# A change to a kernel

A Trainium2 kernel in Tile. Each change is traced through the code before it is run; then its result is given, and at the end why.

## The inputs

From the reference program:

~~~python
D_MODEL = 1024
BATCH = 1
SEQ = 1024
DEPTH = 1
D_MIX = D_MODEL
D_A = D_MIX // 2
D_B = D_MIX - D_A
N_HEADS_A = 4
HEAD_DIM_A = D_A // N_HEADS_A
CHUNK = 128
N_GROUPS_B = 4
GROUP_DIM_B = D_B // N_GROUPS_B
D_IN = 3 * D_A + 2 * D_B
EPS = 1e-6
kernel_name = "hybrid_gmlp_fnet_encoder_layer"
_first_inputs = setup_inputs
_narrow_inputs = setup_inputs
_drawn_inputs = setup_inputs
def setup_inputs(seed: int = 0) -> dict:
    key = jax.random.key(seed)
    ks = jax.random.split(key, 16)
    f32 = jnp.float32
    x = jax.random.normal(ks[0], (BATCH, SEQ, D_MODEL), f32)
    pre_g = 1.0 + 0.02 * jax.random.normal(ks[1], (DEPTH, D_MODEL), f32)
    post_g = 1.0 + 0.02 * jax.random.normal(ks[2], (DEPTH, D_MODEL), f32)
    w_in = jax.random.normal(ks[3], (DEPTH, D_MODEL, D_IN), f32) * D_MODEL ** -0.5
    ln_g = 1.0 + 0.02 * jax.random.normal(ks[4], (DEPTH, D_A), f32)
    ln_b = 0.02 * jax.random.normal(ks[5], (DEPTH, D_A), f32)
    w_s = jax.random.normal(ks[6], (DEPTH, N_HEADS_A, CHUNK, CHUNK), f32) * CHUNK ** -0.5
    b_s = 0.02 * jax.random.normal(ks[7], (DEPTH, N_HEADS_A, CHUNK), f32)
    w_f = jax.random.normal(ks[8], (DEPTH, N_GROUPS_B, GROUP_DIM_B, GROUP_DIM_B), f32) * GROUP_DIM_B ** -0.5
    b_f = 0.02 * jax.random.normal(ks[9], (DEPTH, N_GROUPS_B, GROUP_DIM_B), f32)
    w_out = jax.random.normal(ks[10], (DEPTH, D_MIX, D_MODEL), f32) * D_MIX ** -0.5
    return {"x": x, "pre_g": pre_g, "post_g": post_g, "w_in": w_in,
            "ln_g": ln_g, "ln_b": ln_b, "w_s": w_s, "b_s": b_s,
            "w_f": w_f, "b_f": b_f, "w_out": w_out}
def setup_inputs(seed=0):
    import zlib
    import numpy as np
    out = dict(_first_inputs(seed))
    spreads = {}
    factors = {}
    for name, (base, spread) in spreads.items():
        noise = np.random.default_rng([zlib.crc32(name.encode()), seed]).standard_normal(out[name].shape)
        drawn = base * np.exp(spread * noise) if base else spread * noise
        out[name] = __import__('jax').numpy.asarray(drawn.astype(out[name].dtype))
    for name, factor in factors.items():
        out[name] = (out[name] * factor).astype(out[name].dtype)
    return out
def setup_inputs(seed=0):
    out = dict(_narrow_inputs(seed))
    wider = {'post_g': 4.42, 'ln_g': 7.21, 'ln_b': 6.11, 'b_s': 6.78, 'b_f': 4.28}
    for name, times in wider.items():
        mean = out[name].mean()
        out[name] = (mean + times * (out[name] - mean)).astype(out[name].dtype)
    return out
def setup_inputs(seed=0):
    import zlib
    import numpy as np
    out = dict(_drawn_inputs(seed))
    spreads = {}
    factors = {}
    for name, (base, spread) in spreads.items():
        noise = np.random.default_rng([zlib.crc32(name.encode()), seed]).standard_normal(out[name].shape)
        drawn = base * np.exp(spread * noise) if base else spread * noise
        out[name] = __import__('jax').numpy.asarray(drawn.astype(out[name].dtype))
    for name, factor in factors.items():
        out[name] = (out[name] * factor).astype(out[name].dtype)
    return out
~~~

## The kernel

This version passes the check below.

~~~python
from contextlib import ExitStack
import concourse.bass as bass
import concourse.tile as tile
from concourse import mybir
from concourse.masks import make_identity
from concourse._compat import with_exitstack
F32 = mybir.dt.float32
F32R = mybir.dt.float32r
AF = mybir.ActivationFunctionType
ALU = mybir.AluOpType
PE = mybir.EngineType.PE
P = 128
S = 1024
D = 1024
KT = D // P
EPS = 1e-6
WARM = 9
RSQRT2 = 0.7071067811865476
@with_exitstack
def encoder_layer_kernel(
    ctx: ExitStack,
    tc: tile.TileContext,
    xT: bass.AP,
    x: bass.AP,
    w_nat: bass.AP,
    w_fea: bass.AP,
    w_out: bass.AP,
    w_sT: bass.AP,
    w_f: bass.AP,
    vec: bass.AP,
    b_s: bass.AP,
    post_g: bass.AP,
    dft: bass.AP,
    out: bass.AP,
):
    nc = tc.nc
    big = ctx.enter_context(tc.tile_pool(name="big", bufs=1))
    con = ctx.enter_context(tc.tile_pool(name="con", bufs=1))
    sm = ctx.enter_context(tc.tile_pool(name="sm", bufs=4))
    ps = ctx.enter_context(tc.tile_pool(name="ps", bufs=8, space=bass.MemoryType.PSUM))
    NS = 40
    def slot(name, shape=(P, 1024), dt=F32):
        return big.tile(list(shape), dt, tag="S", name=name, bufs=NS)
    def raw_slot(name):
        return big.tile([P, 1024], F32, tag="raw", name=name, bufs=4)
    def bank(name):
        return ps.tile([P, 512], F32, tag="ps", name=name)
    def split(src, hi, lo, hi_on_act=True):
        if hi_on_act:
            nc.scalar.copy(hi, src)
        else:
            nc.vector.tensor_copy(hi, src)
        nc.vector.tensor_tensor(lo, src, hi.bitcast(F32), op=ALU.subtract)
    def mm3(o, lh, ll, rh, rl, start, stop):
        nc.tensor.matmul(o, lh, rh, start=start, stop=False)
        nc.tensor.matmul(o, lh, rl, start=False, stop=False)
        nc.tensor.matmul(o, ll, rh, start=False, stop=stop)
    xr0 = raw_slot("xr0")
    wv0 = raw_slot("wv0")
    vec_sb = con.tile([P, 20], F32, name="vec_sb")
    nc.sync.dma_start(xr0[:, 0:512], xT[0, :, 0:512])
    nc.sync.dma_start(wv0[:, 0:512], w_nat[1, 0])
    nc.gpsimd.dma_start(vec_sb, vec)
    nc.sync.dma_start(xr0[:, 512:1024], xT[0, :, 512:1024])
    pre_g, ln_g, b_f, ln_b = (vec_sb[:, a:b] for a, b in ((0, 8), (8, 12), (12, 16), (16, 20)))
    ones = con.tile([P, P], F32, name="ones")
    nc.vector.memset(ones, 1.0)
    ones_r = con.tile([P, P], F32R, name="ones_r")
    nc.scalar.copy(ones_r, ones)
    expo = con.tile([P, 8], F32, name="expo")
    nc.gpsimd.memset(expo, -0.5)
    eps = con.tile([P, 1], F32, name="eps")
    nc.gpsimd.memset(eps, EPS)
    ident = con.tile([P, P], F32, name="ident")
    make_identity(nc, ident)
    def rsqrt(dst, src):
        nc.gpsimd.tensor_tensor(dst, src, expo[:, 0:src.shape[1]], op=ALU.pow)
    pe_order = tc.manual_schedule(engines={PE})
    ctx.enter_context(pe_order)
    warm = bank("warm")
    for i in range(WARM):
        nc.tensor.matmul(warm[:, 0:P], ones, ones, start=True, stop=True)
    halves = [slice(0, 512), slice(512, 1024)]
    hh, hl, wv = [], [], []
    sq = slot("sq")
    for kt in range(KT):
        if kt == 0:
            xr = xr0
        else:
            xr = raw_slot(f"xr{kt}")
            nc.sync.dma_start(xr, xT[kt])
        if kt % 2 == 0:
            wr = wv0 if kt == 0 else raw_slot(f"wv{kt}")
            wv.append((slot(f"wvh{kt}", (P, 2, 512), F32R), slot(f"wvl{kt}", (P, 2, 512), F32R)))
        wrv = wr.rearrange("p (k n) -> p k n", k=2)[:, kt % 2]
        wh, wl = (t[:, kt % 2] for t in wv[-1])
        if kt > 0:
            nc.sync.dma_start(wrv, w_nat[1, kt])
        h = slot(f"hh{kt}", dt=F32R)
        l = slot(f"hl{kt}", dt=F32R)
        hh.append(h)
        hl.append(l)
        if kt == 0:
            split(wrv, wh, wl, hi_on_act=False)
        for sl in (halves if kt == 0 else [slice(0, 1024)]):
            nc.scalar.activation(h[:, sl], xr[:, sl], AF.Copy, scale=pre_g[:, kt:kt + 1])
            nc.vector.scalar_tensor_tensor(l[:, sl], xr[:, sl], pre_g[:, kt:kt + 1], h[:, sl].bitcast(F32), op0=ALU.mult, op1=ALU.subtract)
        if kt > 0:
            split(wrv, wh, wl)
        if kt == 0:
            nc.scalar.activation(sq, xr, AF.Square)
        else:
            sq1 = slot(f"sq{kt}")
            nc.scalar.activation(sq1, xr, AF.Square)
            nc.vector.tensor_tensor(sq, sq, sq1, op=ALU.add)
    sqh = slot("sqh", dt=F32R)
    sql = slot("sql", dt=F32R)
    split(sq, sqh, sql)
    def tok(t, t1):
        return t[:, t1::8]
    def chunk(t, c):
        return t[:, c * P:(c + 1) * P]
    def row_sum(o, hi, lo, sl):
        nc.tensor.matmul(o, ones_r, hi[:, sl], start=True, stop=False)
        nc.tensor.matmul(o, ones_r, lo[:, sl], start=False, stop=True)
    rcol = con.tile([P, 16], F32, name="rcol")
    msq = con.tile([P, 8], F32, name="msq")
    R = con.tile([P, S], F32, name="R")
    Rq = slot("Rq")
    def stat_rows(i):
        prow = bank(f"prow{i}")
        row_sum(prow, sqh, sql, halves[i])
        nc.scalar.copy(Rq[:, halves[i]], prow)
    def diagonal(o, t, scale):
        nc.vector.scalar_tensor_tensor(sm.tile([P, P], F32, name="junk", bufs=2), t, scale, ident, op0=ALU.mult, op1=ALU.mult, accum_out=o)
    def stat_finish():
        for i in range(8):
            diagonal(msq[:, i:i + 1], chunk(Rq, i), 1.0 / D)
        nc.vector.tensor_scalar_add(msq, msq, EPS)
        rsqrt(rcol[:, 0:8], msq)
    def rstd_row():
        nc.scalar.activation(R, Rq, AF.Sqrt, bias=eps, scale=1.0 / D)
        nc.vector.reciprocal(R, R)
        t = slot("newton")
        nc.vector.tensor_tensor(t, R, R, op=ALU.mult)
        nc.vector.scalar_tensor_tensor(t, Rq, D * EPS, t, op0=ALU.add, op1=ALU.mult)
        nc.vector.tensor_scalar(t, t, -0.5 / D, 1.5, op0=ALU.mult, op1=ALU.add)
        nc.vector.tensor_tensor(R, R, t, op=ALU.mult)
        for i in range(8):
            diagonal(rcol[:, 8 + i:9 + i], tok(R, i), 1.0)
    v = []
    def v_finish(c, pv):
        if c % 2 == 0:
            v.append(slot(f"v{c}", (P, 2, 512)))
        vt = v[-1][:, c % 2]
        nc.scalar.activation(vt, pv, AF.Gelu, scale=rcol[:, c:c + 1])
        st = sm.tile([P, 6], F32, name="st")
        nc.vector.bn_stats(st, vt)
        mv = sm.tile([P, 2], F32, name="mv")
        nc.vector.bn_aggr(mv, st)
        ve = sm.tile([P, 1], F32, name="ve")
        nc.vector.tensor_scalar_add(ve, mv[:, 1:2], EPS)
        rs = sm.tile([P, 1], F32, name="rs")
        rsqrt(rs, ve)
        nc.vector.tensor_scalar(vt, vt, mv[:, 0:1], rs, op0=ALU.subtract, op1=ALU.mult)
    def v_step(pv, c, kt):
        wh, wl = (t[:, kt % 2] for t in wv[kt // 2])
        mm3(pv, chunk(hh[kt], c), chunk(hl[kt], c), wh, wl, kt == 0, kt == KT - 1)
    def load_pair(src, name):
        wr = raw_slot(f"{name}r")
        nc.sync.dma_start(wr.rearrange("p (k n) -> p k n", k=2), src.rearrange("k p n -> p k n"))
        wh = slot(f"{name}h", (P, 2, 512), F32R)
        wl = slot(f"{name}l", (P, 2, 512), F32R)
        split(wr.rearrange("p (k n) -> p k n", k=2), wh, wl)
        return wh, wl
    ws_sb = con.tile([P, 512], F32, name="ws_sb")
    Tb = con.tile([P, 512], F32, name="Tb")
    cs_sb = con.tile([P, 2, P], F32, name="cs_sb")
    wf_sb = con.tile([P, 512], F32, name="wf_sb")
    def const_load():
        nc.sync.dma_start(ws_sb, w_sT)
        nc.sync.dma_start(Tb, b_s.broadcast_to([P, 512]))
        nc.sync.dma_start(cs_sb, dft[:, 1040:1296].rearrange("p (a b) -> p a b", a=2))
        nc.sync.dma_start(wf_sb, w_f)
    pvs = [bank(f"pv{c}") for c in range(7)]
    for cs in (range(4), range(4, 7)):
        for term in range(3):
            for c in cs:
                nc.tensor.matmul(pvs[c], chunk((hl if term == 2 else hh)[0], c), wv[0][term == 1][:, 0], start=term == 0, stop=False)
    for kt in range(1, KT):
        for c in range(7):
            v_step(pvs[c], c, kt)
            if kt == KT - 1:
                v_finish(c, pvs[c])
            if kt == 5 and c in (3, 6):
                stat_rows(c // 6)
        if kt == 5:
            stat_finish()
            wz = [load_pair(w_nat[0, 2 * i:2 * i + 2], f"wz{i}") for i in range(4)]
            const_load()
            rstd_row()
    pv = bank("pv7")
    for kt in range(KT):
        v_step(pv, 7, kt)
    v_finish(7, pv)
    def feature_load(f):
        wr = raw_slot(f"wf{f}r")
        nc.sync.dma_start(wr, w_fea[f])
        wh = slot(f"wf{f}h", dt=F32R)
        wl = slot(f"wf{f}l", dt=F32R)
        split(wr, wh, wl)
        return wh, wl
    wq = [feature_load(f) for f in range(2)]
    dft_sb = slot("dft_sb", (P, 1040))
    nc.sync.dma_start(dft_sb, dft[:, 0:1040])
    z = []
    def z_block(t1):
        pz = bank(f"pz{t1}")
        for kt in range(KT):
            wh, wl = (t[:, kt % 2] for t in wz[kt // 2])
            mm3(pz, tok(hh[kt], t1), tok(hl[kt], t1), wh, wl, kt == 0, kt == KT - 1)
        if t1 % 2 == 0:
            z.append(slot(f"z{t1}", (P, 2, 512)))
        nc.scalar.activation(z[-1][:, t1 % 2], pz, AF.Copy, scale=rcol[:, 8 + t1:9 + t1])
    Z = []
    def dft_group(g):
        H = slot(f"H{g}", (P, 8, 130))
        for j in range(4):
            ph = bank(f"ph{g}{j}")
            for i, t1 in enumerate((j, j + 4)):
                nc.tensor.matmul(ph[:, i * 130:(i + 1) * 130], z[t1 // 2][:, t1 % 2, g * P:(g + 1) * P], dft_sb[:, t1 * 130:(t1 + 1) * 130], start=i == 0, stop=i == 1, skip_group_check=True)
            nc.scalar.copy(H[:, j::4, :], ph[:, 0:260].rearrange("p (i n) -> p i n", i=2))
        T = slot(f"T{g}", (P, 8, 130))
        nc.vector.tensor_tensor(T[:, 4:8], H[:, 0:4], H[:, 4:8], op=ALU.add)
        nc.vector.tensor_tensor(H[:, 4:8], H[:, 0:4], H[:, 4:8], op=ALU.subtract)
        nc.vector.tensor_tensor(T[:, 0:2], T[:, 4:6], T[:, 6:8], op=ALU.add)
        nc.vector.tensor_tensor(T[:, 2:4], T[:, 4:6], T[:, 6:8], op=ALU.subtract)
        Zg = slot(f"Z{g}", (P, 2, 8, 65))
        def ri(t):
            return t.rearrange("p (r k) -> p r k", r=2)
        def zz(a, b):
            if a <= b:
                flat = Zg.rearrange("p r k n -> p (r k) n")
                return flat[:, a:a + 8 + (b - a) + 1:8 + (b - a), :]
            flat = Zg.rearrange("p r k n -> p (r k) n")
            return flat[:, a:b + 8 + 1:8 + b - a, :]
        def tt(o, a, b, op):
            nc.vector.tensor_tensor(o, a, b, op=op)
        c0, d0, c1, d1 = (ri(T[:, i]) for i in range(4))
        b0, b1, b2, b3 = (ri(H[:, 4 + i]) for i in range(4))
        p_, m_, ep, em = (ri(T[:, 4 + i]) for i in range(4))
        tt(zz(0, 0), c0, d0, ALU.add)
        tt(zz(4, 4), c0, d0, ALU.subtract)
        tt(zz(2, 6), c1, d1[:, ::-1], ALU.add)
        tt(zz(6, 2), c1, d1[:, ::-1], ALU.subtract)
        tt(p_, b1, b3, ALU.add)
        tt(m_, b1, b3, ALU.subtract)
        tt(ep, b0, b2[:, ::-1], ALU.add)
        tt(em, b0, b2[:, ::-1], ALU.subtract)
        np_, nm = c0, c1
        tt(np_, m_, p_[:, ::-1], ALU.add)
        tt(nm, m_, p_[:, ::-1], ALU.subtract)
        def stt(o, n, c, e):
            nc.vector.scalar_tensor_tensor(o, n, c, e, op0=ALU.mult, op1=ALU.add)
        stt(zz(1, 7), np_, RSQRT2, ep)
        stt(zz(5, 3), np_, -RSQRT2, ep)
        stt(zz(7, 1), nm, RSQRT2, em)
        stt(zz(3, 5), nm, -RSQRT2, em)
        Z.append(Zg)
    cw = {}
    def channel_dft():
        cwh = slot("cwh", (P, 2, 512), F32R)
        cwl = slot("cwl", (P, 2, 512), F32R)
        for i in range(2):
            pc = bank(f"pc{i}")
            mm3(pc, csh[:, i], csl[:, i], wfh, wfl, True, True)
            split(pc, cwh[:, i], cwl[:, i])
            cw[i] = (cwh[:, i], cwl[:, i])
    def gate_bias():
        pt = bank("pt")
        row_sum(pt, wss[:, 0], wss[:, 1], slice(0, 512))
        for hd in range(4):
            sl = slice(hd * P, (hd + 1) * P)
            nc.vector.scalar_tensor_tensor(Tb[:, sl], pt[:, sl], ln_b[:, hd:hd + 1], Tb[:, sl], op0=ALU.mult, op1=ALU.add)
    wss = slot("wss", (P, 2, 512), F32R)
    split(ws_sb, wss[:, 0], wss[:, 1])
    for t1 in range(8):
        z_block(t1)
        if t1 == 4:
            gate_bias()
    def feature_tile(f, epilogue, between=None):
        wh, wl = wq[f]
        for half, sl in enumerate(halves):
            pf = bank(f"pf{f}{half}")
            for kt in range(KT):
                ks = slice(kt * P, (kt + 1) * P)
                mm3(pf, wh[:, ks], wl[:, ks], hh[kt][:, sl], hl[kt][:, sl], kt == 0, kt == KT - 1)
            if between and half == 0:
                between()
            epilogue(half, sl, pf)
        if f + 2 < 12:
            wq.append(feature_load(f + 2))
    Bf = []
    def fourier_group(g):
        Bg = slot(f"B{g}", (P, 8, P))
        Bf.append(Bg)
        gs = slice(g * P, (g + 1) * P)
        zs = Z[g]
        for half in range(2):
            pp = bank(f"pp{g}{half}")
            pq = bank(f"pq{g}{half}")
            for o, r in ((pp, 0), (pq, 1)):
                zh, zl = (t[:, r, half * 4:half * 4 + 4, :] for t in zs)
                mm3(o[:, 0:260], cw[r][0][:, gs], cw[r][1][:, gs], zh, zl, True, True)
            pb = sm.tile([P, 4, 65], F32, name="pb", bufs=2)
            nc.scalar.activation(pb.rearrange("p k n -> p (k n)"), pp[:, 0:260], AF.Identity, bias=b_f[:, g:g + 1])
            qv = pq[:, 0:260].rearrange("p (k n) -> p k n", k=4)
            nc.vector.tensor_tensor(Bg[:, half * 4:half * 4 + 4, 0:65], pb, qv, op=ALU.add)
            lo = 4 - half * 4
            rev = Bg[:, lo:lo + 4, 127:64:-1][:, ::-1, :]
            nc.vector.tensor_tensor(rev, pb[:, :, 1:64], qv[:, :, 1:64], op=ALU.subtract)
    A = {}
    def gate_head(hd):
        A[hd] = slot(f"A{hd}")
        hs = slice(hd * P, (hd + 1) * P)
        tb = Tb[:, hs].unsqueeze(1).broadcast_to([P, 4, P])
        for half, sl in enumerate(halves):
            pg = bank(f"pg{hd}{half}")
            for i in range(4):
                c = half * 4 + i
                nc.tensor.matmul(pg[:, i * P:(i + 1) * P], v[c // 2][:, c % 2, hs], ws_sb[:, hs], start=i == 0, stop=i == 3, skip_group_check=True)
            nc.vector.scalar_tensor_tensor(A[hd][:, sl].rearrange("p (c n) -> p c n", c=4), pg.rearrange("p (c n) -> p c n", c=4), ln_g[:, hd:hd + 1], tb, op0=ALU.mult, op1=ALU.add)
    mh, ml = [], []
    def scaled(pf, sl, func):
        t = sm.tile([P, 512], F32, name="t", bufs=4)
        nc.vector.tensor_tensor(t, pf, R[:, sl], op=ALU.mult)
        nc.scalar.activation(t, t, func)
        return t
    def u_epilogue(f):
        def run(half, sl, pf):
            t = scaled(pf, sl, AF.Gelu)
            nc.vector.tensor_tensor(A[f][:, sl], A[f][:, sl], t, op=ALU.mult)
        return run
    def g_epilogue(f, src):
        m0 = slot(f"mh{f}", dt=F32R)
        m1 = slot(f"ml{f}", dt=F32R)
        mh.append(m0)
        ml.append(m1)
        def run(half, sl, pf):
            t = scaled(pf, sl, AF.Silu)
            nc.vector.tensor_tensor(t, t, src[:, sl], op=ALU.mult)
            split(t, m0[:, sl], m1[:, sl])
        return run
    for f in range(4):
        feature_tile(f, u_epilogue(f), lambda: gate_head(f))
        dft_group(f)
        if f == 1:
            wfs = slot("wfs", (P, 2, 512), F32R)
            css = slot("css", (P, 2, 2, P), F32R)
            wfh, wfl, csh, csl = wfs[:, 0], wfs[:, 1], css[:, 0], css[:, 1]
            split(wf_sb, wfh, wfl)
            split(cs_sb, csh, csl)
    channel_dft()
    for f in range(4, 8):
        zs = slot(f"Zh{f - 4}", (P, 2, 8, 65), F32R), slot(f"Zl{f - 4}", (P, 2, 8, 65), F32R)
        split(Z[f - 4], *zs)
        Z[f - 4] = zs
        feature_tile(f, g_epilogue(f - 4, A[f - 4]))
        fourier_group(f - 4)
    woh, wol = [[], []], [[], []]
    def out_load(half, i):
        wr = raw_slot(f"wo{half}{i}")
        wrv = wr.rearrange("p (k n) -> p k n", k=2)
        nc.sync.dma_start(wrv, w_out[2 * i:2 * i + 2, :, half * 512:(half + 1) * 512].rearrange("k p n -> p k n"))
        wh = slot(f"wo{half}{i}h", (P, 2, 512), F32R)
        wl = slot(f"wo{half}{i}l", (P, 2, 512), F32R)
        split(wrv, wh, wl)
        woh[half].append(wh)
        wol[half].append(wl)
    for f in range(8, 12):
        feature_tile(f, g_epilogue(f - 4, Bf[f - 8].rearrange("p k n -> p (k n)")))
        out_load(0, f - 8)
    for i in range(4):
        out_load(1, i)
    pg_sb = slot("pg_sb")
    nc.sync.dma_start(pg_sb, post_g.broadcast_to([P, D]))
    nc.vector.tensor_scalar_mul(pg_sb, pg_sb, float(D) ** 0.5)
    x_t = x.rearrange("(c p) d -> c p d", c=8)
    out_t = out.rearrange("(c p) d -> c p d", c=8)
    xin, yt, ssq = {}, {}, {}
    def x_load(i):
        xin[i] = raw_slot(f"x{i}")
        nc.sync.dma_start(xin[i], x_t[i])
    def y_part(i, j, lo, hi):
        w = hi - lo
        half, a = lo // 512, lo % 512
        py = bank(f"py{i}{j}")[:, 0:w]
        ss = slice(i * P, (i + 1) * P)
        for e in range(8):
            mm3(py, mh[e][:, ss], ml[e][:, ss], woh[half][e // 2][:, e % 2, a:a + w], wol[half][e // 2][:, e % 2, a:a + w], e == 0, e == 7)
        if j == 0:
            ssq[i] = sm.tile([P, 4], F32, name="ssq")
            yt[i] = slot(f"y{i}")
        jk = sm.tile([P, 512], F32, name="jk", bufs=2)
        nc.scalar.activation(jk[:, 0:w], py, AF.Square, accum_out=ssq[i][:, j:j + 1])
        return py
    def y_scale(i, py, lo, hi):
        nc.vector.tensor_tensor(yt[i][:, lo:hi], py, pg_sb[:, lo:hi], op=ALU.mult)
    def y_tile(i, parts, outs):
        n = len(parts)
        part = sm.tile([P, 1], F32, name="part")
        rs = sm.tile([P, 1], F32, name="rsy")
        for j, (lo, hi) in enumerate(parts):
            py = y_part(i, j, lo, hi)
            if j < n - 1:
                y_scale(i, py, lo, hi)
                prev = D * EPS if j == 0 else part
                nc.vector.tensor_scalar_add(part, ssq[i][:, j:j + 1], prev)
            yield
        nc.vector.tensor_tensor(part, ssq[i][:, n - 1:n], part, op=ALU.add)
        rsqrt(rs, part)
        y_scale(i, py, lo, hi)
        for lo, hi in outs:
            nc.vector.scalar_tensor_tensor(yt[i][:, lo:hi], yt[i][:, lo:hi], rs, xin[i][:, lo:hi], op0=ALU.mult, op1=ALU.add)
            nc.sync.dma_start(out_t[i][:, lo:hi], yt[i][:, lo:hi])
        yield
    parts = [(0, 512), (512, 1024)]
    for i in range(3):
        x_load(i)
    first = [y_tile(i, parts, [(0, D)]) for i in range(2)]
    for _ in range(3):
        for g in first:
            next(g)
    for i in range(2, 8):
        if i > 2:
            x_load(i)
        last = i == 7
        for _ in y_tile(i, [(0, 512), (512, 768), (768, 1024)] if last else parts, [(0, 384), (384, 768), (768, 1024)] if last else [(0, D)]):
            pass
def _dft_consts():
    import numpy as np
    t2, t1, k2 = np.arange(128)[:, None, None], np.arange(8)[None, :, None], np.arange(65)[None, None, :]
    a = 2 * np.pi * ((k2 * (8 * t2 + t1)) % 1024) / 1024
    m = np.stack([np.cos(a), -np.sin(a)], axis=2).reshape(128, 1040)
    c = np.arange(128)
    b = 2 * np.pi * ((c[:, None] * c[None, :]) % 128) / 128
    n = 1.0 / np.sqrt(1024.0 * 128.0)
    return np.concatenate([m, n * np.cos(b), n * np.sin(b)], axis=1).astype(np.float32)
def kernel(**inputs):
    import numpy as np
    import concourse.bacc as _bacc
    from concourse.bass_utils import run_bass_kernel_spmd as _run
    a = {k: np.asarray(v) for k, v in inputs.items()}
    x = a["x"][0]
    w = a["w_in"][0]
    u, v, ga, z, gb = (w[:, i * 512:(i + 1) * 512] for i in range(5))
    fea = np.concatenate([u, ga, gb], axis=1).reshape(8, 128, 12, 128).transpose(2, 1, 0, 3).reshape(12, 128, 1024)
    arrays = {
        "xT": x.T.reshape(8, 128, 1024),
        "x": x,
        "w_nat": np.stack([z.reshape(8, 128, 512), v.reshape(8, 128, 512)]),
        "w_fea": fea,
        "w_out": a["w_out"][0].reshape(8, 128, 1024),
        "w_sT": a["w_s"][0].transpose(2, 0, 1).reshape(128, 512),
        "w_f": a["w_f"][0].transpose(1, 0, 2).reshape(128, 512),
        "vec": np.concatenate([a["pre_g"].reshape(8, 128).T, a["ln_g"].reshape(4, 128).T, a["b_f"].reshape(4, 128).T, a["ln_b"].reshape(4, 128).T], axis=1),
        "b_s": a["b_s"].reshape(1, 512),
        "post_g": a["post_g"].reshape(1, 1024),
        "dft": _dft_consts(),
    }
    arrays = {f"in_{k}": np.ascontiguousarray(v) for k, v in arrays.items()}
    nc = _bacc.Bacc("TRN2", target_bir_lowering=False, num_devices=1)
    args = {k[3:]: nc.dram_tensor(k, v.shape, mybir.dt.from_np(v.dtype), kind="ExternalInput").ap() for k, v in arrays.items()}
    args["out"] = nc.dram_tensor("out_0", (S, D), F32, kind="ExternalOutput").ap()
    with tile.TileContext(nc) as tc:
        encoder_layer_kernel(tc, **args)
    r = _run(nc, [arrays], core_ids=[0])
    return r.results[0]["out_0"].reshape(1, S, D)
~~~

## The check

Each version is built for the chip and then run in the instruction-level simulator with its race detector on. The run must end, and the outputs must be finite and agree with the reference within bounds. A version can fail by a data race, a semaphore race, a deadlock, NaN or inf, wrong values, a read of memory that it has not written, or a refusal by the build. The simulator fills memory that was never written with NaN and refuses most reads of bytes that still belong to an earlier tile. Tile gives a tile its slot at its first write; tiles of one tag take their slots in the order in which the code first writes them, while other ready work may be reordered; a deadlock over slots is found when the kernel is built. The race detector takes semaphore waits and drains, with what follows from them, as order. Queue order serves between TensorE's matmuls and transposes, except in the row-tile case below; on another engine it does not order a compute instruction's write after an earlier compute instruction's read, whatever the distance. It also counts as data races, when nothing orders them, two engines on one PSUM bank and 32-partition quadrant, reads included; two matmuls from different row tiles of one tiling mode into one bank and quadrant; and two Pool instructions in which different Q7 cores both read or both write the same 16 partitions, the cores being counted from each operand's start partition. A wait on an engine's compute instruction covers its earlier compute instructions. Most reads of SBUF or PSUM bytes last written under another tensor's name are refused, padding included.

## Change 1, to the kernel above

~~~diff
--- before.py
+++ after.py
@@ -38,7 +38,7 @@
     con = ctx.enter_context(tc.tile_pool(name="con", bufs=1))
     sm = ctx.enter_context(tc.tile_pool(name="sm", bufs=4))
     ps = ctx.enter_context(tc.tile_pool(name="ps", bufs=8, space=bass.MemoryType.PSUM))
-    NS = 40
+    NS = 24
     def slot(name, shape=(P, 1024), dt=F32):
         return big.tile(list(shape), dt, tag="S", name=name, bufs=NS)
     def raw_slot(name):
@@ -81,7 +81,8 @@
     for i in range(WARM):
         nc.tensor.matmul(warm[:, 0:P], ones, ones, start=True, stop=True)
     halves = [slice(0, 512), slice(512, 1024)]
-    hh, hl, wv = [], [], []
+    hh, hl = (big.tile([P, KT, S], F32R, name=n) for n in ("hh", "hl"))
+    wv = []
     sq = slot("sq")
     for kt in range(KT):
         if kt == 0:
@@ -96,10 +97,7 @@
         wh, wl = (t[:, kt % 2] for t in wv[-1])
         if kt > 0:
             nc.sync.dma_start(wrv, w_nat[1, kt])
-        h = slot(f"hh{kt}", dt=F32R)
-        l = slot(f"hl{kt}", dt=F32R)
-        hh.append(h)
-        hl.append(l)
+        h, l = hh[:, kt], hl[:, kt]
         if kt == 0:
             split(wrv, wh, wl, hi_on_act=False)
         for sl in (halves if kt == 0 else [slice(0, 1024)]):
@@ -165,7 +163,7 @@
         nc.vector.tensor_scalar(vt, vt, mv[:, 0:1], rs, op0=ALU.subtract, op1=ALU.mult)
     def v_step(pv, c, kt):
         wh, wl = (t[:, kt % 2] for t in wv[kt // 2])
-        mm3(pv, chunk(hh[kt], c), chunk(hl[kt], c), wh, wl, kt == 0, kt == KT - 1)
+        mm3(pv, chunk(hh[:, kt], c), chunk(hl[:, kt], c), wh, wl, kt == 0, kt == KT - 1)
     def load_pair(src, name):
         wr = raw_slot(f"{name}r")
         nc.sync.dma_start(wr.rearrange("p (k n) -> p k n", k=2), src.rearrange("k p n -> p k n"))
@@ -186,7 +184,7 @@
     for cs in (range(4), range(4, 7)):
         for term in range(3):
             for c in cs:
-                nc.tensor.matmul(pvs[c], chunk((hl if term == 2 else hh)[0], c), wv[0][term == 1][:, 0], start=term == 0, stop=False)
+                nc.tensor.matmul(pvs[c], chunk((hl if term == 2 else hh)[:, 0], c), wv[0][term == 1][:, 0], start=term == 0, stop=False)
     for kt in range(1, KT):
         for c in range(7):
             v_step(pvs[c], c, kt)
@@ -214,11 +212,20 @@
     dft_sb = slot("dft_sb", (P, 1040))
     nc.sync.dma_start(dft_sb, dft[:, 0:1040])
     z = []
+    def z_gather(t1):
+        g = slot(f"zgh{t1}", (P, KT, P), F32R), slot(f"zgl{t1}", (P, KT, P), F32R)
+        for o, h in zip(g, (hh, hl)):
+            nc.vector.tensor_copy(o, h.bitcast(F32)[:, :, t1::8])
+        return g
+    zg = {0: z_gather(0)}
     def z_block(t1):
+        if t1 < 7:
+            zg[t1 + 1] = z_gather(t1 + 1)
+        gh, gl = zg[t1]
         pz = bank(f"pz{t1}")
         for kt in range(KT):
             wh, wl = (t[:, kt % 2] for t in wz[kt // 2])
-            mm3(pz, tok(hh[kt], t1), tok(hl[kt], t1), wh, wl, kt == 0, kt == KT - 1)
+            mm3(pz, gh[:, kt], gl[:, kt], wh, wl, kt == 0, kt == KT - 1)
         if t1 % 2 == 0:
             z.append(slot(f"z{t1}", (P, 2, 512)))
         nc.scalar.activation(z[-1][:, t1 % 2], pz, AF.Copy, scale=rcol[:, 8 + t1:9 + t1])
@@ -294,7 +301,7 @@
             pf = bank(f"pf{f}{half}")
             for kt in range(KT):
                 ks = slice(kt * P, (kt + 1) * P)
-                mm3(pf, wh[:, ks], wl[:, ks], hh[kt][:, sl], hl[kt][:, sl], kt == 0, kt == KT - 1)
+                mm3(pf, wh[:, ks], wl[:, ks], hh[:, kt, sl], hl[:, kt, sl], kt == 0, kt == KT - 1)
             if between and half == 0:
                 between()
             epilogue(half, sl, pf)
~~~

### Trace

1. The diff, hunk by hunk.
- `NS = 40` becomes `NS = 24`: ring of tag `S`, pool `big`.
- `hh`, `hl` become two tiles `[P, KT, S]` F32R, 32768 bytes per partition each, named "hh" and "hl".
- The `kt` loop takes `h, l = hh[:, kt], hl[:, kt]`; sixteen `S` tiles disappear.
- `v_step` and the first-`kt` matmuls index `[:, kt]` and `[:, 0]`.
- New `z_gather(t1)`: two `S` tiles `zgh`/`zgl`, `(P, KT, P)` F32R, written by VectorE `tensor_copy`; `z_block` reads them with a one-block prefetch.
- `feature_tile` reads `hh[:, kt, sl]` and `hl[:, kt, sl]`.

2. Space per partition. The widest `S` tile is `(P, 1040)` or `(P, 8, 130)`, 4160 bytes (130 × 32).
- `S`: 24 × 4160 = 99840. `hh` + `hl`: 65536. `raw`: 4 × 4096 = 16384.
- `con`: 96 + 512 + 512 + 32 + 32 + 512 + 64 + 32 + 4096 + 2048 + 2048 + 1024 + 2048 = 13056.
- `sm`: junk 1024; seven small tags (`st`, `mv`, `ve`, `rs`, `ssq`, `part`, `rsy`) at 4 × 32 = 896; `pb` 2 × 1056 = 2112; `t` 8192; `jk` 4096; sum 16320.
- Total 211136. The Trainium skill's SBUF page gives about 208 KiB usable, 212992. It fits, 1024 bytes smaller than before.

3. Could `hh` and `hl` share one slot, since both come from one generator expression? They carry different names, "hh" and "hl". The inline `sm.tile([P, P], F32, name="junk", bufs=2)` has no variable to take a tag from, so the name serves as the tag. Two tags, one slot each.

4. Are the new views legal and filled? `h[:, sl]` for `kt` writes row `kt` of `hh`, 1024 columns; `l` does the same in `hl`. `chunk(hh[:, kt], c)` is `[P, 128]` of that row. At kt = 0, 4 and 7 the writer is the ACT copy or DVE `scalar_tensor_tensor` of that trip, under the same tile name. `feature_tile` reads 512 columns of a written row. All shapes match the former ones.

5. `z_gather`: `h.bitcast(F32)[:, :, t1::8]` gives `[P, 8, 128]`, equal to `o`. Both operands are in SBUF and start at partition 0; the starts are multiples of 4 bytes. The output is F32R from an fp32 view, the form `split` uses in `nc.vector.tensor_copy(hi, src)`. The values are already rounded, so a copy keeps them. `gh[:, kt]` holds tokens `t1, t1+8, ...`, the order `tok` gave. All eight rows are written before the gather, because the call comes after the loading loop and Tile tracks the dependence. Values for `z` hold.

6. Slots up to the gathers. At kt = 5, eight `wv`, eight `wz`, `Rq` and `newton` make 18, `sqh`/`sql` being released by the `row_sum` matmuls already issued. With `v0..v6` and after `Rq`/`newton`, 20. After `pv7` the `wv` tiles go: `wz` 8, `v` 4, `wq` 4, `dft_sb`, `wss` = 18.

7. Does the prefetch overfill 24?
- Block 0: zg0 and zg1 give 22. The last reads of zg0 precede the write of `z0`, so the count falls to 20 and then 21.
- Block 4: gather 5 makes 18 + `z0`, `z2` + zg4, zg5 = 24. `z4` is written after block 4's matmuls, which release zg4.
- Block 5: gather 6 would make 18 + 3 + 4 = 25, but `wss` is last read by `gate_bias`, placed on PE after block 4 and before block 5. Its release does not need gather 6, so 24.
- Block 7: 17 + zg7 2 + four `z` = 23.
This stretch is tight and closes on `row_sum(pt, wss[:, 0], wss[:, 1], slice(0, 512))`.

8. Feature phase, f = 0..7. After block 7: `v` 4, `wq` 4, `dft_sb`, `z` 4 = 13. f = 0 adds `A0`, then `H0`, `T0`, `Z0` = 17, falling to 15. f = 1 peaks at 19 and leaves 19 with `wfs` and `css`. f = 2 peaks at 23 and leaves 21. f = 3 adds `A3` (22), drops four `v`, peaks at 21, and ends at 14 once `z` and `dft_sb` go. `cwh`/`cwl` replace `wfs`/`css`. Each of f = 4..7 nets +1; after f = 7 and the release of `cw`: `wq` 4, `mh`/`ml` 8, `Bf` 4 = 16.

9. f = 8..11. Each adds `mh`, `ml`, drops one `B`, then `out_load(0, ·)` adds two.
- After f = 8: 19. After f = 9: 22.
- f = 10: 24 at its `mh`/`ml`, then `B2` and the `wf10` pair go and two `wo` come: 23.
- f = 11: `mh7` takes slot 24 and `ml7` finds none. Is that a cycle? The `wf11` pair is released by half 1's matmuls, which do not read `ml7` and need only a PSUM bank whose reader `scaled` is free. No cycle.
- `out_load(0, 3)`: `mh`/`ml` 16 + `wo0` 6 + 2 = 24, `B3` being gone.

10. The next first write is `out_load(1, 0)`: `wh = slot(f"wo{half}{i}h", (P, 2, 512), F32R)`. All 24 slots hold `mh0..7`, `ml0..7` and the eight `wo0` tiles. Who releases any? `y_part` reads `mh[e][:, ss], ml[e][:, ss]` for every e in each token tile, through i = 7, and `woh[half][e // 2]` with half 0 through i = 7's first part. So no `mh`, `ml` or `wo0` tile is released before the PE has reached the last token tile.

11. Can the PE reach it? `first = [y_tile(i, parts, [(0, D)]) for i in range(2)]` runs (i=0, j=0), (i=1, j=0), then (i=0, j=1) with lo = 512, half = 1, reading `woh[1][0]`. PE is under `tc.manual_schedule(engines={PE})`, so later matmuls do not pass this one. It needs `wo10h`, whose first write needs a slot held until i = 7. That closes a cycle.

12. Does reordering help? Demand at this point is 16 + 16 = 32 tiles live together, plus `pg_sb` and `y0`. The former 40 covered it because the sixteen `hh`/`hl` slots returned to the ring after f = 11. Those bytes now belong to the tags "hh" and "hl" and never serve tag `S`. Even the `y0` slot, needed by `y_scale(0, ...)`, comes later in first-write order. No schedule supplies 32 from 24.

13. Weighing. Operands, space, values and the tight gather stretch close. The slot cycle at `out_load(1, 0)` holds on every schedule and is met when the build schedules the kernel, before simulation. The forecast is a deadlock over tag `S` slots.

Verdict before the run: it deadlocks (chance of passing: 2 in 100).

### Result

The version deadlocked.

~~~text
DeadlockException: Deadlock detected!
Tile wo10h_1997 (needed by I-1999, InstTensorCopy from kernel.py::50) is waiting for a slot of tag 'S' of pool 'big' (bufs=24); all of that tag's slots are held by mh0_1311, mh1_1410, mh2_1509, mh3_1608, mh4_1703, mh5_1779, mh6_1855, mh7_1925, ml0_1312, ml1_1411, ml2_1510, ml3_1609, ml4_1704, ml5_1780, ml6_1856, ml7_1926, wo00h_1775, wo00l_1776, wo01h_1851, wo01l_1852, wo02h_1921, wo02l_1922, wo03h_1991, wo03l_1992.
Tile x0_2022 (needed by I-2023, InstDMACopy from kernel.py::400) is waiting for a slot of tag 'raw' of pool 'big' (bufs=4); all of that tag's slots are held by wo10_1995, wo11_2001, wo12_2007, wo13_2013.
If the tiles on a line above must be live at the same time, raise bufs= for their tag or give some of them another tag.
  line 482, in kernel: with tile.TileContext(nc) as tc:
~~~

## Trying a fix

Steps 10 and 11 found it. `wo10h_1997` waits for tag `S` of pool `big`, whose 24 slots hold `mh0`-`mh7`, `ml0`-`ml7` and the eight `wo0` tiles. The output phase needs the bytes of `hh` and `hl` back, under their own tags.

~~~diff
--- before.py
+++ after.py
@@ -82,5 +82,5 @@
         nc.tensor.matmul(warm[:, 0:P], ones, ones, start=True, stop=True)
     halves = [slice(0, 512), slice(512, 1024)]
-    hh, hl = (big.tile([P, KT, S], F32R, name=n) for n in ("hh", "hl"))
+    hh, hl = (big.tile([P, KT, S], F32R, tag=n, name=n) for n in ("hh", "hl"))
     wv = []
     sq = slot("sq")
@@ -124,5 +124,5 @@
     rcol = con.tile([P, 16], F32, name="rcol")
     msq = con.tile([P, 8], F32, name="msq")
-    R = con.tile([P, S], F32, name="R")
+    R = con.tile([P, S], F32, tag="R", name="R")
     Rq = slot("Rq")
     def stat_rows(i):
@@ -380,6 +380,6 @@
         wrv = wr.rearrange("p (k n) -> p k n", k=2)
         nc.sync.dma_start(wrv, w_out[2 * i:2 * i + 2, :, half * 512:(half + 1) * 512].rearrange("k p n -> p k n"))
-        wh = slot(f"wo{half}{i}h", (P, 2, 512), F32R)
-        wl = slot(f"wo{half}{i}l", (P, 2, 512), F32R)
+        wh = wo1[:, i] if half else slot(f"wo{half}{i}h", (P, 2, 512), F32R)
+        wl = wo1[:, 4 + i] if half else slot(f"wo{half}{i}l", (P, 2, 512), F32R)
         split(wrv, wh, wl)
         woh[half].append(wh)
@@ -388,7 +388,9 @@
         feature_tile(f, g_epilogue(f - 4, Bf[f - 8].rearrange("p k n -> p (k n)")))
         out_load(0, f - 8)
+    wo1 = big.tile([P, 8, 2, 512], F32R, tag="hh", name="wo1")
+    yall = big.tile([P, 8, D], F32, tag="hl", name="yall")
     for i in range(4):
         out_load(1, i)
-    pg_sb = slot("pg_sb")
+    pg_sb = con.tile([P, D], F32, tag="R", name="pg_sb")
     nc.sync.dma_start(pg_sb, post_g.broadcast_to([P, D]))
     nc.vector.tensor_scalar_mul(pg_sb, pg_sb, float(D) ** 0.5)
@@ -408,5 +410,5 @@
         if j == 0:
             ssq[i] = sm.tile([P, 4], F32, name="ssq")
-            yt[i] = slot(f"y{i}")
+            yt[i] = yall[:, i]
         jk = sm.tile([P, 512], F32, name="jk", bufs=2)
         nc.scalar.activation(jk[:, 0:w], py, AF.Square, accum_out=ssq[i][:, j:j + 1])
~~~

`wo1` and `yall` take 32768 bytes each, exactly the slots of `hh` and `hl`, and `pg_sb` takes the 4096 of `R`; all three are last read by f = 11, which waits for none of the new tiles. Tag `S` ends at 24, the space total stays 211136, and the four `raw` slots return once `wo10`-`wo13` are split. The remaining risk is a fault in the gathers that the build stopped short of running. Chance of passing: 88 in 100.

The patched version passed the check.

The pass confirms that `wo1`, `yall` and `pg_sb` fit in the slots of `hh`, `hl` and `R`, and that the gathers give right values without a race in the simulator; the patched version was not run on a chip. The patch cures the fault and keeps the two large tiles and `z_gather`. It gives up early splitting: `wo1` waits for the last read of all of `hh`. No run tested the two explicit `tag=` lines alone.

## Why change 1 failed

The rule comes from the check text: a tile takes its slot at its first write, tiles of one tag in code order, and the build stops if no slot can be released. Before the change, tag `S` had 40 slots and held the sixteen `hh`/`hl` tiles, whose slots came back after the last feature matmuls. The second half of the output weights and the `y` tiles took them.

On a chip. The build stops while the instructions are being ordered, so no program exists and nothing reaches a chip.

The trace in hindsight. The forecast was right, by the right cause. Steps 10 and 11 decided it, and both hold, as does step 12's demand of 32 against 24. The space sum of 211136 and the gather counts of step 7 recount too. The failed build already settled the tight spots of steps 7 and 9, since its holders include `ml7` and `wo03l`. The values and races of the gathers, which that build left unrun, passed in the patched version, as step 5 argued for the values.

To carry over. When tiles are moved out of a shared ring and its slot count is cut, recount the live set at every phase, the last one included, because the moved tiles' slots may have been what later tiles reused.
